# A change to a kernel

A Trainium2 kernel in Tile. Each change is traced through the code before it is run; then its result is given, and at the end why.

## The inputs

From the reference program:

~~~python
D_MODEL = 1024
BATCH = 1
SEQ = 256
DEPTH = 1
CHUNK = 64
Q_BLOCK = 128
RMS_EPS = 1e-6
ROPE_THETA = 10000.0
MAX_STREAM_OFFSET_CHUNKS = 512
DA_HEADS = 8
DA_HEAD_DIM = 64
DA_QK_WIDTH = DA_HEADS * 2 * DA_HEAD_DIM
DA_V_DIM = 2 * DA_HEAD_DIM
DA_V_WIDTH = DA_HEADS * DA_V_DIM
MLA_HEADS = 8
MLA_Q_RANK = 384
MLA_KV_RANK = 256
MLA_NOPE_DIM = 128
MLA_ROPE_DIM = 64
MLA_V_DIM = 128
MLA_QK_DIM = MLA_NOPE_DIM + MLA_ROPE_DIM
MLA_V_WIDTH = MLA_HEADS * MLA_V_DIM
IN_SPLITS = (DA_QK_WIDTH, DA_QK_WIDTH, DA_V_WIDTH, MLA_Q_RANK, MLA_KV_RANK, MLA_ROPE_DIM,
             D_MODEL, D_MODEL)
IN_COLS = sum(IN_SPLITS)
D_FF = ((8 * D_MODEL // 3 + 255) // 256) * 256
DEPTH_2 = 2
N_MIXERS = 2
N_RET_LAYERS = (DEPTH_2 + N_MIXERS - 1) // N_MIXERS
N_SB_LAYERS = DEPTH_2 // N_MIXERS
PLE_DIM = 256
D_FF_2 = 2816
FFN_RES_WEIGHT = 0.5
RET_HEADS = 4
RET_DK = D_MODEL // RET_HEADS
RET_QK = RET_HEADS * RET_DK
RET_DV = 2 * RET_DK
RET_V = RET_HEADS * RET_DV
RET_CHUNK = 128
def setup_inputs(seed=0):
    out = dict(first_inputs(seed))
    for name, value in second_inputs(seed + 1).items():
        if name != "x":
            out[name + "_2"] = value
    return out
def setup_inputs(seed=0):
    import zlib
    import numpy as np
    out = dict(_drawn_inputs(seed))
    spreads = {}
    factors = {'q_a_norm': 5.659,
     'kv_a_norm': 3.984,
     'lambda_q1': 2.746,
     'lambda_k1': 7.796,
     'lambda_q2': 8.0,
     'lambda_k2': 3.137,
     'da_subln': 4.724}
    for name, (base, spread) in spreads.items():
        noise = np.random.default_rng([zlib.crc32(name.encode()), seed]).standard_normal(out[name].shape)
        drawn = base * np.exp(spread * noise) if base else spread * noise
        out[name] = __import__('jax').numpy.asarray(drawn.astype(out[name].dtype))
    for name, factor in factors.items():
        out[name] = (out[name] * factor).astype(out[name].dtype)
    return out
~~~

## The kernel

This version passes the check below. Parts that the changes do not touch are left out, as marked.

~~~python
import math
from contextlib import ExitStack
import numpy as np
import concourse.bass as bass
import concourse.tile as tile
from concourse import mybir
from concourse._compat import with_exitstack
F32 = mybir.dt.float32
F32R = mybir.dt.float32r
I32 = mybir.dt.int32
AF = mybir.ActivationFunctionType
ALU = mybir.AluOpType
AX = mybir.AxisListType
PSUM = bass.MemoryType.PSUM
P = 128
T = 256
D = 1024
KT = D // P
# ... lines 19 to 22 left out
LAMBDA_INIT = 0.8 - 0.6 * math.exp(-0.3 * 0)
DA_SCALE = 64.0**-0.5
MLA_SCALE = 192.0**-0.5
SB_SCALE = 128.0**-0.5
MAGIC = 12582912.0
C1 = 6.28125
C2 = float(np.float32(math.floor((2 * math.pi - C1) * 2**20) / 2**20))
C3 = float(np.float32(2 * math.pi - C1 - C2))
PI_IN = 3.1415925
CHUNK = 2048
# ... lines 33 to 40 stand in the diff
FILL_STICK = (10, 10, 24)
TURN_AT = 3
WCOLS = 4204 * P
HIDDEN = ((0, 4), (4, 8), (8, 12), (12, 16), (16, 20), (20, 22))
R_MIX, R_FFN, R_G2 = 0, 1, 2
V_MIX_PRE, V_MIX_POST, V_FFN_PRE, V_FFN_POST = 0, 8, 16, 24
V_QA, V_KVA, V_SUBLN, V_GN, V_G2 = 32, 35, 37, 38, 54
NV = 54 + 2 * 8 * 8
K_ID, K_F1, K_F2, NK = 0, 128, 129, 130
K_TRI, K_M01, K_NEG, NKS = 0, 128, 256, 384
def constants():
# ... lines 52 to 56 left out
    for at in (192, 448):
        m[0, at : at + 64] = NEG
# ... lines 59 to 68 left out
    for h in range(4):
# ... lines 70 to 72 left out
        at = 256 * h
        d[:, at : at + P] = inner / 16.0
        d[:, at + P : at + 2 * P] = zeta[:, None] * xi[None, :] / 16.0
    return c, t, d, m
class Weights:
    def __init__(self):
        self.parts = []
    def __call__(self, at, n=P):
        for c0, c1, hi, lo in self.parts:
            if c0 <= at and at + n <= c1:
                return hi[:, at - c0 : at - c0 + n], lo[:, at - c0 : at - c0 + n]
        raise ValueError((at, n))
class Filler:
    def __init__(self):
        self.tasks, self.done = [], set()
    def add(self, key, task, when=lambda: True):
# ... lines 89 to 108 left out
    def until(self, key):
        while key not in self.done:
            assert self.step(), (key, [t[0] for t in self.tasks])
class Build:
    def __init__(self, ctx, tc, aps):
        self.ctx, self.tc, self.nc = ctx, tc, tc.nc
        self.aps = aps
        self.plan = []
        self.at = 0
# ... lines 118 to 123 left out
        self.sm = pool("sm", 2)
        self.tmp = pool("tmp", 2)
        self.psm = pool("psm", 4, space=PSUM)
        self.psa = pool("psa", 4, space=PSUM)
        self.filler, self.behind, self.late = Filler(), None, []
        self.later = None
    def chunk(self, blocks, each=None):
        nc = self.nc
        n = sum(len(cols) for _, _, _, cols in blocks)
        assert n <= CHUNK
        self.plan.append(blocks)
        r = self.raw.tile([P, CHUNK], F32, name="w_raw", tag="r")
        w = self.aps["w"][self.at : self.at + P * n].rearrange("(p n) -> p n", p=P)
        self.at += P * n
        if each is None:
            nc.sync.dma_start(r[:, :n], w)
        ends = np.cumsum([len(cols) for *_, cols in blocks]).tolist()
        pieces = -(-n // SUB)
        W, c0 = Weights(), 0
        for i in range(pieces):
            c1 = min(e for e in ends if e * pieces >= n * (i + 1))
            hi = self.hip.tile([P, SUB], F32R, name="w_hi", tag="a")
            lo = self.lop.tile([P, SUB], F32R, name="w_lo", tag="b")
            m = c1 - c0
            if each is not None:
                each(i)
                nc.sync.dma_start(r[:, c0:c1], w[:, c0:c1])
            nc.scalar.copy(hi[:, :m], r[:, c0:c1])
            nc.vector.tensor_sub(lo[:, :m], r[:, c0:c1], hi[:, :m].bitcast(F32))
            W.parts.append((c0, c1, hi, lo))
            c0 = c1
        return W
    def mm3(self, ps, w, x, start, stop):
        nc = self.nc
        mm = lambda a, b, **k: nc.tensor.matmul(ps, a, b, skip_group_check=True, **k)
        mm(w[0], x[0], start=start, stop=False)
        mm(w[0], x[1], start=False, stop=False)
        self.behind = mm(w[1], x[0], start=False, stop=stop).ins
    def mat(self, *a, **k):
        steps = self.mat_steps(*a, **k)
        while True:
            try:
                next(steps)
            except StopIteration as e:
                return e.value
    def mat_steps(self, specs, X, nk, each=None, then=None, avail=None):
        n = len(specs)
        mm = lambda *a, **k: self.nc.tensor.matmul(*a, skip_group_check=True, **k)
        ps = [self.main_ps() for _ in range(0, n, 2)]
        outs = [ps[i // 2][:, i % 2, :] for i in range(n)]
        steps = -(-nk * n * P // CHUNK)
        per = -(-nk // steps)
        for k0 in range(0, nk, per):
            ks = range(k0, min(nk, k0 + per))
            W = self.chunk([(name, lead, k, cols) for k in ks for name, lead, cols in specs], each)
            for k in ks:
                while avail is not None and avail() <= k:
                    yield 0
                hi, lo = X[0][:, k, :], X[1][:, k, :]
                w = [W(((k - k0) * n + i) * P) for i in range(n)]
                for i in range(n):
                    mm(outs[i], w[i][0], hi, start=k == 0 and i % 2 == 0, stop=False)
# ... lines 186 to 209 stand in the diff
        per = CHUNK // width
        for g in groups:
            at = {}
            for i in range(0, len(g), per):
                W = self.chunk([(name, lead, k, cols) for k in g[i : i + per] for name, lead, cols in parts])
                at.update({k: (W, x * width) for x, k in enumerate(g[i : i + per])})
            for b in range(2):
                if g is groups[0] and before[b] is not None:
                    before[b]()
                left = len(parts) * len(g)
                for j, (*_, cols) in enumerate(parts):
                    for k in g:
                        left -= 1
                        W, c = at[k]
                        x = tuple(t[:, k, b * P : (b + 1) * P] for t in X)
                        self.mm3(banks[b][j], x, W(c + starts[j], len(cols)), k == groups[0][0], k == groups[-1][-1])
                        if left == TURN_AT:
                            self.turn_at = self.behind
                yield b, g is groups[-1]
    def banks(self, pool, tag, n=512):
        return [[pool.tile([P, 512], F32, name="ps", tag=tag)[:, :n] for _ in range(2)] for _ in range(2)]
    def split(self, src, hi, lo, scale=None):
        nc = self.nc
        if scale is None:
            nc.scalar.copy(hi, src)
            nc.vector.tensor_sub(lo, src, hi.bitcast(F32))
        else:
            nc.scalar.activation(hi, src, AF.Copy, scale=scale)
            nc.vector.scalar_tensor_tensor(lo, src, scale, hi.bitcast(F32), op0=ALU.mult, op1=ALU.subtract)
    def sumsq(self, n, tile):
        nc = self.nc
        ss = self.psa.tile([P, 2], F32, name="ss", tag="a")
        acc = self.tmp.tile([P, T], F32, name="acc", tag="acc", bufs=1)
        for i in range(n):
            src = tile(i)
            sq = acc if i == 0 else self.tmp.tile([P, T], F32, name="sq", tag="sq")
            nc.scalar.activation(sq, src, AF.Square)
            if i:
                nc.gpsimd.tensor_add(acc, acc, sq)
            yield i, src
        for b in range(2):
            nc.tensor.matmul(
                ss[:, b : b + 1], acc[:, b * P : (b + 1) * P], self.ones[:, 0:1],
# ... lines 253 to 255 left out
    def power(self, v, n):
        r = self.sm.tile([P, n], F32, name="r", tag=f"r{n}", bufs=4)
        self.nc.gpsimd.tensor_tensor(r, v, self.mhalf[:, :n], op=ALU.pow)
        return r
    def rstd(self, n, scale=1.0):
        v = self.sm.tile([P, 2], F32, name="v", tag="v")
        self.nc.vector.tensor_scalar(v, self.ss, scale / n, EPS, op0=ALU.mult, op1=ALU.add)
        return self.power(v, 2)
    def bcast(self, r):
        nc = self.nc
        rb = self.psa.tile([P, T], F32, name="rb", tag="a")
        for b in range(2):
            nc.tensor.matmul(
                rb[:, b * P : (b + 1) * P], r[:, b : b + 1].to_broadcast([P, P]), self.ident, start=True, stop=True
            )
        return rb
    def bcast_sb(self, r, tag, out=None):
        rb = self.bcast(r)
        if out is None:
            out = self.sm.tile([P, T], F32, name="rbs", tag=tag, bufs=1)
        self.nc.scalar.copy(out, rb)
        return out
    def halves(self):
        return [self.act.tile([P, KT, T], F32R, name=f"x_{x}", tag=f"x{x}") for x in ("hi", "lo")]
    def prenorm(self, g):
        nc = self.nc
        hi, lo = self.halves()
        pieces = iter(range(KT))
        def each(_):
# ... lines 285 to 300 stand in the diff
                    nc.vector.tensor_scalar_mul(hi[:, k, :], pt[:, i, :], gk)
                else:
                    nc.scalar.activation(hi[:, k + i, :], pt[:, i, :], AF.Copy, scale=gk)
            for i in range(2):
                self.last = nc.vector.scalar_tensor_tensor(
# ... lines 306 to 311 stand in the diff
                self.norm(b, self.r, 1.0)
            yield
            with self.at_pe():
# ... lines 315 to 321 stand in the diff
        return self.power(v, 1)
    def end_tile(self, name, n):
        pool, tag = self.ends[name] if isinstance(self.ends, dict) else (self.ends, name)
        return pool.tile([P, n], F32, name=name, tag=tag)
    def square(self, src, out, scale):
        sq = self.tmp.tile([P, 512], F32, name="sq", tag="sq")
        self.nc.scalar.activation(sq, src, AF.Square, scale=scale, accum_out=out)
    def residual(self, b, srcs, gains, c, scale):
        nc = self.nc
        with self.urgent():
            s = self.sm.tile([P, 2], F32, name="s2", tag="s2")
            og = self.end_tile("og", D).rearrange("p (j n) -> p j n", j=2)
            for j, src in enumerate(srcs):
                self.square(src, s[:, j : j + 1], math.sqrt(c / D) / scale)
                if j:
                    r = self.rms(s, c)
                nc.vector.tensor_mul(og[:, j, :], src, gains[:, j * 512 : (j + 1) * 512])
            if scale != 1.0:
                r1, r = r, self.sm.tile([P, 1], F32, name="r1", tag="r1s")
                nc.vector.tensor_scalar_mul(r, r1, 1.0 / scale)
            for j in range(2):
                h = self.h[:, b, j * 512 : (j + 1) * 512]
                nc.vector.scalar_tensor_tensor(h, og[:, j, :], r, h, op0=ALU.mult, op1=ALU.add)
    def features(self, b, X, g, R, c):
        nc = self.nc
        with self.urgent():
            tiles = []
            for j in range(2):
                pt = self.psa.tile([P, 4, P], F32, name="xt", tag="a")
                with self.tc.issue_after(self.turn_at):
                    for i in range(4):
                        k = 4 * j + i
                        nc.tensor.transpose(pt[:, i, :], self.h[:, b, k * P : (k + 1) * P], self.ident)
                tiles += [(4 * j + i, pt[:, i, :]) for i in range(4)]
            half = lambda x, k: X[x][:, k, b * P : (b + 1) * P]
            for k, t in tiles:
                a = nc.scalar.activation(half(0, k), t, AF.Copy, scale=g[:, k : k + 1])
            for k, t in tiles:
                v = nc.vector.scalar_tensor_tensor(
                    half(1, k), t, g[:, k : k + 1], half(0, k).bitcast(F32), op0=ALU.mult, op1=ALU.subtract
                )
        self.late.append(lambda: self.behind_tiles(a.ins, v.ins, lambda: self.norm(b, R, c)))
# ... lines 364 to 377 left out
    def next_stage(self, g, c=1.0):
        X = self.halves()
        R = self.sm.tile([P, 2], F32, name="R", tag="R")
        return X, R, [lambda b=b: self.features(b, X, g, R, c) for b in range(2)]
    def gain_row(self, i):
        t = self.end_tile("gr", D)
        self.nc.gpsimd.dma_start(t, self.aps["rows"][i : i + 1, :].to_broadcast([P, D]))
        return t
    def end_stage(self, name, lead, Y, nk, row, c=1.0, first=None, pend=()):
        gains = self.gain_row(row)
        half = lambda j: (name, lead, range(j * 512, (j + 1) * 512))
        if first is None:
            parts, tail = [half(0), half(1)], 4
            banks = self.banks(self.psm, "m")
        else:
            parts, tail = [half(1)], 8
            new = [self.main_ps() for _ in range(2)]
            banks = [[t.rearrange("p a t -> p (a t)")] for t in new]
        per = CHUNK // (512 * len(parts))
        ks = list(range(nk))
        groups = [ks[i : min(i + per, nk - tail)] for i in range(0, nk - tail, per)] + [ks[nk - tail :]]
        pend = list(pend)
        for b, done in self.tokens(parts, Y, nk, banks, groups):
            while pend:
                pend.pop(0)()
            if done:
                self.residual(b, [first[b], banks[b][0]] if first else banks[b], gains, c, 1.0)
    def vec(self, at, n):
        return self.vecs[:, at : at + n]
    def scaled(self, at, n, c):
        t = self.const.tile([P, n], F32, name=f"g{at}", tag=f"g{at}")
        self.nc.vector.tensor_scalar_mul(t, self.vec(at, n), c)
        return t
    def setup(self):
        nc, const, aps = self.nc, self.const, self.aps
        self.h = self.act.tile([P, 2, D], F32, name="h", tag="h")
        self.h0 = self.h.rearrange("p b d -> p (b d)").rearrange("p (k t) -> p k t", k=KT)
        self.vecs = const.tile([P, NV], F32, name="vecs")
        self.kc = const.tile([P, NK], F32, name="kc")
        nc.scalar.dma_start(self.kc[:, :P], aps["kc"][:, :P])
        nc.scalar.dma_start(self.vecs[:, :KT], aps["vecs"][:, :KT])
        self.pos = self.tmp.tile([P, T], I32, name="pos", tag="s")
        self.lam = self.tmp.tile([P, 4 * 64], F32, name="lam", tag="s")
# ... lines 421 to 431 stand in the diff
        nc.sync.dma_start(self.pos, aps["pos1"].to_broadcast([P, T]))
        nc.sync.dma_start(self.vecs[:, KT:], aps["vecs"][:, KT:])
        nc.sync.dma_start(self.lam, aps["lam"].to_broadcast([P, 4 * 64]))
    def setup_more(self):
        nc, const, aps = self.nc, self.const, self.aps
        mk = self.tmp.tile([1, 4 * P], F32, name="mk", tag="sq")
        nc.gpsimd.dma_start(mk, aps["mk"])
        masks = self.rounded(const, "masks", mk)
        self.q0, self.k1 = masks[:, 0:P], masks[:, P:]
        self.cos1, self.sin1 = self.rope_table("1", self.pos, self.kc[:, K_F1 : K_F1 + 1], const)
        lt = self.lam
        pr = self.tmp.tile([P, 2, 64], F32, name="pr", tag="a")
        l4 = lt.rearrange("p (a b) -> p a b", a=4)
        nc.vector.tensor_mul(pr, l4[:, 0:2, :], l4[:, 2:4, :])
        sm = self.sm.tile([P, 2], F32, name="lsum", tag="v")
        nc.vector.tensor_reduce(sm, pr, axis=AX.X, op=ALU.add)
        le = self.sm.tile([P, 2], F32, name="lexp", tag="v")
        with self.tc.issue_after(self.last_sin):
            nc.scalar.activation(le, sm, AF.Exp)
        self.nlam = const.tile([P, 1], F32, name="nlam")
        nc.vector.tensor_sub(self.nlam, le[:, 1:2], le[:, 0:1])
        nc.vector.tensor_scalar_add(self.nlam, self.nlam, -LAMBDA_INIT)
    def rounded(self, pool, name, src):
        t = pool.tile(list(src.shape), F32R, name=name)
        self.nc.vector.tensor_copy(t, src)
        return t
    def rope_table(self, n, pos, freq, pool):
        nc, tmp = self.nc, self.tmp
        V = nc.vector
        t = lambda tag: tmp.tile([P, T], F32, name=f"t{tag}", tag=tag)
        ang, q = t("a"), t("t")
        V.tensor_scalar_mul(ang, pos, freq)
        V.tensor_scalar(q, ang, 1.0 / (2 * math.pi), MAGIC, op0=ALU.mult, op1=ALU.add)
        V.tensor_scalar_add(q, q, -MAGIC)
        for c in (C1, C2, C3):
            V.scalar_tensor_tensor(ang, q, -c, ang, op0=ALU.mult, op1=ALU.add)
        m = t("t")
        V.scalar_tensor_tensor(m, ang, -1.0, ang, op0=ALU.mult, op1=ALU.max)
        V.tensor_scalar(m, m, -1.0, math.pi / 2, op0=ALU.mult, op1=ALU.add)
# ... lines 471 to 486 left out
    def rope(self, ps, cs, out, stack=False):
        nc = self.nc
        c, s = cs
        wide = lambda a: a[:, None, :].to_broadcast([P, 2, T])
        t1 = self.ph.tile([P, 2, T], F32, name="t1", tag="ra")
        t2 = self.ph.tile([P, 2, T], F32, name="t2", tag="rb")
# ... lines 493 to 504 left out
    def main_ps(self):
        return self.psm.tile([P, 2, T], F32, name="ps", tag="m")
    def ffn(self, X, R, before, names, lead, row, c):
        nc = self.nc
        gate, up, down = names
        A = [self.big.tile([P, FF, T], F32R, name=f"a_{x}", tag=f"a{x}") for x in ("hi", "lo")]
        pend = []
        def hidden(m0, m1, b, banks):
# ... lines 513 to 517 left out
            def turned():
                pt = self.psa.tile([P, 4, P], F32, name="at", tag="a")[:, : m1 - m0, :]
                for i in range(m1 - m0):
                    nc.tensor.transpose(pt[:, i, :], a[:, i * P : (i + 1) * P], self.ident)
                self.split(pt, *[t[:, m0:m1, b * P : (b + 1) * P] for t in A])
            pend.append(turned)
        for m0, m1 in HIDDEN:
# ... lines 525 to 527 left out
            per = 4 if m0 == 0 or n < 512 else 2
# ... lines 529 to 535 left out
        with self.tc.tile_pool(name="ends", bufs=1) as self.ends:
            self.end_stage(down, lead, A, FF, row, c, pend=pend)
    def scores(self, Ss, parts):
        mm = self.nc.tensor.matmul
        with self.at_pe():
            for S in Ss:
                mm(S, self.q0, self.k1, start=True, stop=False, skip_group_check=True)
            for b in range(2):
                at = slice(0, P) if b == 0 else slice(P, 3 * P)
# ... lines 545 to 549 left out
    def softmax(self, Ss, scale):
        nc = self.nc
        n = len(Ss)
        cols = (slice(0, P), slice(P, 3 * P))
# ... lines 554 to 561 left out
        for e, S in enumerate(Ss):
            for b in range(2):
                i = slice(2 * e + b, 2 * e + b + 1)
                nc.scalar.activation(
                    p[:, e, cols[b]], S[:, cols[b]], AF.Exp, bias=nm[:, i], scale=scale, accum_out=sums[:, i]
                )
        rs = self.sm.tile([P, 4], F32, name="rs", tag="rs")
        nc.vector.reciprocal(rs[:, : 2 * n], sums[:, : 2 * n])
        return p, rs
    def transposed(self, p):
        nc = self.nc
        pt = self.psa.tile([P, 3 * P], F32, name="pt", tag="a")
        with self.at_pe():
            for b in range(3):
                nc.tensor.transpose(pt[:, b * P : (b + 1) * P], p[:, b * P : (b + 1) * P], self.ident)
        out = self.ph.tile([P, 3 * P], F32, name="pts", tag="pts", bufs=2)
        nc.scalar.copy(out, pt)
        return out
    def values(self, v, p):
        mm = self.nc.tensor.matmul
        o = self.psa.tile([P, T], F32, name="o", tag="a")
        with self.at_pe():
# ... lines 584 to 586 left out
    def token_steps(self, name, lead, X, nk, cols, avail=None):
        ps = [self.main_ps().rearrange("p a t -> p (a t)") for _ in range(2)]
        for k0 in range(0, nk, 4):
            ks = range(k0, min(nk, k0 + 4))
            W = self.chunk([(name, lead, k, cols) for k in ks])
            for j, k in enumerate(ks):
                while avail is not None and avail() <= k:
                    yield 0
                for b in range(2):
                    x = tuple(t[:, k, b * P : (b + 1) * P] for t in X)
                    self.mm3(ps[b], x, W(j * 512, 512), k == 0, k == nk - 1)
                yield 12
        return ps
    def urgent(self):
        return self.tc.high_priority(100)
    def at_pe(self):
        return self.tc.issue_after(self.behind)
    def values_out(self, v, c, r, pss):
        for b, ps in enumerate(pss):
# ... lines 606 to 636 stand in the diff
        cr1 = self.rope_scaled(self.cos1, self.sin1, rbs, mix, "1")
        kr = tile("kr")
        def latent(at, n, gv, tag):
            hi, lo = [tile(f"{tag}_{x}", dt=F32R, n=n) for x in "hl"]
            def part(k):
                self.split(zt[:, at + k, :], hi[:, k, :], lo[:, k, :], self.vec(gv + k, 1))
                return zt[:, at + k, :]
            for _ in self.sumsq(n, part):
                pass
            return (hi, lo), self.rstd(n * P)
        oa = [tile(f"oa_{x}", dt=F32R, n=KT) for x in "hl"]
        va = mix.tile([P, 2, D], F32, name="va", tag="va")
        gsub = self.scaled(V_SUBLN, 1, 1.0 - LAMBDA_INIT)
        F = self.filler = Filler()
        proj, S, T_, V = {}, {}, {}, {}
        count = {"S": 0, "V": 0, "O": 0}
# ... lines 653 to 663 stand in the diff
            proj[j] = tile("q", "q", 2), tile("k", "k", 2)
            for x in range(2):
                self.rope(ps[x], cr1, proj[j][x], True)
        def da_scores(h):
            q, k = proj[h // 2]
            Ss = [self.psa.tile([P, 3 * P], F32, name="S", tag="a") for _ in range(2)]
            row = lambda t, e: t[64 * e : 64 * e + 64, h % 2, :]
            self.scores(Ss, [[(row(q, e), row(k, e))] for e in range(2)])
            p, rs = self.softmax(Ss, DA_SCALE)
            nc.vector.tensor_scalar_mul(rs[:, 2:4], rs[:, 2:4], self.nlam)
            for b, c in enumerate((slice(0, P), slice(P, 3 * P))):
                nc.vector.tensor_scalar_mul(p[:, 0, c], p[:, 0, c], rs[:, b : b + 1])
                nc.vector.scalar_tensor_tensor(
                    p[:, 0, c], p[:, 1, c], rs[:, 2 + b : 3 + b], p[:, 0, c], op0=ALU.mult, op1=ALU.add
                )
            return p
        def da_out(h, pt):
            o = self.psa.tile([P, 2, P], F32, name="o", tag="a")
            v = va[:, :, h * P : (h + 1) * P]
            with self.at_pe():
                for b, i, j in ((0, 0, 0), (1, 1, 0), (1, 2, 1)):
                    nc.tensor.matmul(o[:, b, :], pt[:, i * P : (i + 1) * P], v[:, j, :], start=j == 0, stop=j == b)
            oo = self.ph.tile([P, 2, P], F32, name="oo", tag="oo", bufs=2)
            v = self.sm.tile([P, 2], F32, name="vs", tag="vs")
            for b in range(2):
                sq = self.ph.tile([P, P], F32, name="sq2", tag="sq2", bufs=2)
                nc.scalar.activation(sq, o[:, b, :], AF.Square, accum_out=v[:, b : b + 1])
            v2 = self.sm.tile([P, 2], F32, name="v2", tag="v2")
            nc.vector.tensor_scalar(v2, v, 1.0 / P, EPS, op0=ALU.mult, op1=ALU.add)
# ... lines 693 to 696 left out
        def da_features(h, oo):
            pt = self.psa.tile([P, T], F32, name="ot", tag="a")
            with self.at_pe():
                for b in range(2):
                    nc.tensor.transpose(pt[:, b * P : (b + 1) * P], oo[:, b, :], self.ident)
            self.split(pt, oa[0][:, h, :], oa[1][:, h, :], gsub)
        vb = mix.tile([P, 2, D], F32, name="vb", tag="vb")
        ob, qr = [], {}
        def mla_key():
            cols = [("w_in", (0,), [c0 + i % 32 for i in range(P)]) for c0 in (3712, 3744)]
            self.rope((yield from self.mat_steps(cols, X, KT))[0], cr1, kr, True)
        def mla_rope(t):
            half = lambda o: ("w_uq", (0,), [(4 * t + h) * 192 + 128 + o + i for h in order for i in range(32)])
            ps = (yield from self.mat_steps([half(0), half(32)], CQ, 3))[0]
            qr[t] = tile("qr", f"qr{t}")
            self.rope(ps, crq, qr[t], True)
        def mla_values(c):
            cols = [(4 * c + h) * 256 + 128 + i for h in range(4) for i in range(P)]
            self.values_out(vb, c, rkv, (yield from self.token_steps("w_ukv", (0,), CKV, 2, cols)))
        def mla_proj(j):
            out = []
            for name, width, nk, XX, rr, tag in (("w_uq", 192, 3, CQ, rq, "q"), ("w_ukv", 256, 2, CKV, rkvb, "k")):
                cols = [range(h * width, h * width + P) for h in (2 * j, 2 * j + 1)]
                ps = (yield from self.mat_steps([(name, (0,), c) for c in cols], XX, nk))[0]
                out.append(tile(tag, tag, 2))
                nc.vector.tensor_mul(out[-1], ps, wide(rr, 2))
            proj[4 + j] = out
        def mla_scores(h):
            q, k = proj[4 + h // 2]
            i, base = h % 4 // 2, 64 * (h % 2)
            Ss = [self.psa.tile([P, 3 * P], F32, name="S", tag="a")]
            rows = slice(base, base + 64)
            self.scores(Ss, [[(q[:, h % 2, :], k[:, h % 2, :]), (qr[h // 4][rows, i, :], kr[rows, i, :])]])
            p, rs = self.softmax(Ss, MLA_SCALE)
            for b, c in enumerate((slice(0, P), slice(P, 3 * P))):
                nc.vector.tensor_scalar_mul(p[:, 0, c], p[:, 0, c], rs[:, b : b + 1])
            return p
        def mla_out(h, pt):
            if not ob:
# ... lines 736 to 753 stand in the diff
        F.add("p1", da_proj(1))
        F.add("va1", da_values(1))
        CQ, rq = latent(0, 3, V_QA, "cq")
        F.fill(FILL_LATENTS[0])
        CKV, rkv = latent(3, 2, V_KVA, "ckv")
        F.fill(FILL_LATENTS[1])
# ... lines 760 to 766 stand in the diff
        F.add("p3", da_proj(3), pair(3))
        F.add("r0", mla_rope(0), pair(3))
        F.add("p4", mla_proj(0), pair(4))
        F.add("vb0", mla_values(0), pair(4))
        F.add("r1", mla_rope(1), pair(5))
        F.add("p5", mla_proj(1), pair(5))
# ... lines 773 to 781 stand in the diff
            F.until(f"p{h // 2}")
            if h >= 8:
                F.until("kr")
                F.until(f"r{(h - 8) // 4}")
            with self.urgent():
                S[h] = da_scores(h) if h < 8 else mla_scores(h - 8)
            count["S"] += 1
        scores(0)
        for h in range(16):
            a, b, c = FILL_DA if h < 8 else FILL_MLA
            F.fill(a)
            if 0 < h <= 8:
                with self.urgent():
                    da_features(h - 1, V[h - 1])
                count["O"] += 1
            if h < 15:
                scores(h + 1)
            F.fill(b)
            with self.urgent():
                pt = self.transposed(S[h][:, 0, :])
            F.fill(c)
            if h < 8:
                F.until(f"va{h // 4}")
                with self.urgent():
# ... lines 806 to 825 stand in the diff
            u = [up.tile([P, 16, T], F32R, name=f"u_{x}") for x in "hl"]
            with tc.tile_pool(name="ret", bufs=1) as rt:
                self.ph = rt
                first = self.ret_heads(rt, X, R, before, u)
            with tc.tile_pool(name="ends", bufs=1) as self.ends:
                self.end_stage("ret_w_out_2", (0,), u, 16, row, first=first)
    def first_half(self, name, Y, nk, avail):
        return (yield from self.token_steps(name, (0,), Y, nk, range(512), avail))
    def ret_heads(self, rt, X, R, before, u):
        nc = self.nc
        spec = lambda c0: ("ret_w_in_2", (0,), range(c0, c0 + P))
        F = self.filler = Filler()
        qk, v, sg, s, on = {}, {}, {}, {}, {}
        count = {"T": 0}
        def turned(h, ps):
            qk[h] = [rt.tile([P, 2, T], F32, name=x, tag=x, bufs=2) for x in "qk"]
            for x in range(2):
                self.rope(ps[x], turn, qk[h][x])
        def proj(h):
            cols = [spec(base + h * 256 + o) for base in (0, 1024) for o in (0, P)]
            turned(h, (yield from self.mat_steps(cols, X, KT)))
        def vcols(h):
            return range(2048 + h * 512, 2048 + (h + 1) * 512)
        def values(h):
            values_out(h, (yield from self.token_steps("ret_w_in_2", (0,), X, KT, vcols(h))))
        def values_out(h, ps):
            v[h] = [rt.tile([P, 2, 512], F32R, name=f"v_{x}", tag=f"v_{x}", bufs=2) for x in "hl"]
            for b, p in enumerate(ps):
                self.split(p, v[h][0][:, b, :], v[h][1][:, b, :], R[:, b : b + 1])
        def gate(h):
            cols = range(4096 + h * 512, 4096 + (h + 1) * 512)
            ps = yield from self.token_steps("ret_w_in_2", (0,), X, KT, cols)
            sg[h] = rt.tile([P, 2, 512], F32, name="sg", tag="sg")
            for b in range(2):
                nc.scalar.activation(sg[h][:, b, :], ps[b], AF.Silu, scale=R[:, b : b + 1])
# ... lines 861 to 863 left out
        first = []
        def out_first():
            first.extend((yield from self.first_half("ret_w_out_2", u, 16, lambda: count["T"])))
        def scores(h):
            q, k = qk[h]
            S = self.psa.tile([P, 3 * P], F32, name="S", tag="a")
# ... lines 870 to 882 left out
        def outputs(h):
# ... lines 884 to 886 left out
            behind = self.behind
# ... lines 888 to 905 left out
        def features(h, i):
            pt = self.psa.tile([P, T], F32, name="ot", tag="a")
# ... lines 908 to 915 left out
        for _ in self.tokens(parts, X, KT, [[p] for p in v0], groups, before):
            self.settle()
        ps = self.mat([spec(base + o) for base in (0, 1024) for o in (0, P)], X, KT)
        values_out(0, v0)
        self.rbs = self.bcast_sb(R, "rbs")
# ... lines 921 to 945 left out
    def stick(self, X, R, before, row):
        nc, tc = self.nc, self.tc
        spec = lambda c0: ("sb_w_in_2", (0,), range(c0, c0 + P))
        with tc.tile_pool(name="stick", bufs=1) as sp:
# ... lines 950 to 962 left out
            qk, z, count = {}, {}, {"V": 0}
# ... lines 964 to 966 left out
            first = []
# ... lines 968 to 973 left out
            def scores(h):
                q = qk[h]
                S = self.psa.tile([P, W3], F32, name="S", tag="a")
# ... lines 977 to 1019 left out
            self.rbs = self.bcast_sb(R, "rbs")
# ... lines 1021 to 1040 left out
            with tc.tile_pool(name="ends", bufs=1) as self.ends:
                self.end_stage("sb_w_out_2", (0,), oT, KT, row, first=first)
    def embed_in(self, i):
        pt = self.tmp.tile([P, SUB], F32, name="pt", tag="sq")
        self.nc.gpsimd.dma_start(pt, self.aps["pT"][:, i * 2 * T : (i + 1) * 2 * T])
        self.split(pt, *self.pe)
    def embed(self, i, e):
        nc = self.nc
        hi, lo = [t.rearrange("p (k t) -> p k t", k=2) for t in self.pe]
        parts = [("ple_w_proj_2", (i,), range(j * 512, (j + 1) * 512)) for j in range(2)]
        banks = self.banks(self.psa, "a")
        for b, _ in self.tokens(parts, (hi, lo), 2, banks, [[0, 1]]):
            for j in range(2):
                nc.scalar.copy(e[:, b, j * 512 : (j + 1) * 512], banks[b][j])
    def ple(self, i, X, R, before, e, row, out=None):
        with self.tc.tile_pool(name="ends", bufs=1) as self.ends:
            self.ple_gate(i, X, R, before, e, row, out)
    def ple_gate(self, i, X, R, before, e, row, out):
# ... lines 1059 to 1063 left out
        for b, done in self.tokens(parts, X, KT, banks, groups, before):
# ... lines 1065 to 1076 left out
            if out is not None:
                for j in range(2):
                    at = slice(j * 512, (j + 1) * 512)
                    nc.sync.dma_start(out[:, b, at], self.h[:, b, at])
    def run(self):
# ... lines 1082 to 1095 left out
        for i in range(2):
# ... lines 1097 to 1099 left out
            mixer = self.stick if i else self.retention
# ... lines 1101 to 1113 left out
def laid_out(plan, inputs):
    flat = np.empty(WCOLS * P, np.float32)
    at = 0
# ... lines 1117 to 1120 left out
        for name, lead, k, cols in blocks:
# ... lines 1122 to 1130 left out
def kernel(**inputs):
# ... lines 1132 to 1154 left out
    aps = {
        k: nc.dram_tensor(f"in_{k}", v.shape, mybir.dt.from_np(v.dtype), kind="ExternalInput").ap()
        for k, v in arrays.items()
    }
    aps["w"] = nc.dram_tensor("in_w", (WCOLS * P,), F32, kind="ExternalInput").ap()
    aps["out"] = nc.dram_tensor("out_0", (P, KT * T), F32, kind="ExternalOutput").ap()
# ... lines 1161 to 1166 left out
~~~

## The check

Each version is built for the chip and then run in the instruction-level simulator with its race detector on. The run must end, and the outputs must be finite and agree with the reference within bounds. A version can fail by a data race, a semaphore race, a deadlock, NaN or inf, wrong values, a read of memory that it has not written, or a refusal by the build. The simulator fills memory that was never written with NaN and refuses most reads of bytes that still belong to an earlier tile. Tile gives a tile its slot at its first write; tiles of one tag take their slots in the order in which the code first writes them, while other ready work may be reordered; a deadlock over slots is found when the kernel is built. The race detector takes semaphore waits and drains, with what follows from them, as order. Queue order serves between TensorE's matmuls and transposes, except in the row-tile case below; on another engine it does not order a compute instruction's write after an earlier compute instruction's read, whatever the distance. It also counts as data races, when nothing orders them, two engines on one PSUM bank and 32-partition quadrant, reads included; two matmuls from different row tiles of one tiling mode into one bank and quadrant; and two Pool instructions in which different Q7 cores both read or both write the same 16 partitions, the cores being counted from each operand's start partition. A wait on an engine's compute instruction covers its earlier compute instructions. Most reads of SBUF or PSUM bytes last written under another tensor's name are refused, padding included.

## Change 1, to the kernel above

~~~diff
--- before.py
+++ after.py
@@ -33,8 +33,7 @@
 SUB = 512
 WB = 12
 REST_AT = 7
-WARM = 8
-NORM_AT = {1: (2, 4), 4: (7,)}
+WARM = (8, 5)
 FILL_LATENTS = (24, 28)
 FILL_DA, FILL_MLA = (30, 48, 26), (8, 10, 10)
 FILL_RET = (30, 40)
@@ -186,24 +185,10 @@
                     mm(outs[i], w[i][1], hi, start=False, stop=False)
                 for i in range(n):
                     self.behind = mm(outs[i], w[i][0], lo, start=False, stop=k == nk - 1).ins
-                if then is not None and k in NORM_AT[n]:
-                    next(then, None)
+                if then is not None:
+                    then(k)
                 yield 3 * n
         return ps
-    def columns(self, name, X, nk, first):
-        spec = lambda m: (name, (0,), range(m * P, (m + 1) * P))
-        for m in range(4):
-            yield m, first[m // 2][:, m % 2, :]
-        per = max(1, CHUNK // (nk * P))
-        for m in range(4, KT):
-            i = (m - 4) % per
-            if i == 0:
-                W = self.chunk([(*spec(x)[:2], k, spec(x)[2]) for x in range(m, m + per) for k in range(nk)])
-            ps = self.main_ps()[:, 0, :]
-            for k in range(nk):
-                x = (X[0][:, k, :], X[1][:, k, :])
-                self.mm3(ps, W((i * nk + k) * P), x, k == 0, k == nk - 1)
-            yield m, ps
     def tokens(self, parts, X, nk, banks, groups, before=(None, None)):
         width = sum(len(cols) for *_, cols in parts)
         starts = np.cumsum([0] + [len(cols) for *_, cols in parts]).tolist()
@@ -285,16 +270,20 @@
             i = next(pieces)
             if i == REST_AT:
                 self.loads()
-            if i >= KT // 2:
-                return
-            k = 2 * i
-            at = slice(k * P, (k + 2) * P)
-            nc.sync.dma_start(self.h[:, :, at], self.aps["x"].rearrange("p (b d) -> p b d", b=2)[:, :, at])
+            if i % 2 == 0:
+                at = slice(i * P, (i + 2) * P)
+                nc.sync.dma_start(self.h[:, :, at], self.aps["x"].rearrange("p (b d) -> p b d", b=2)[:, :, at])
+                if i == 0:
+                    turned(0)
+        def turned(k):
             pt = self.psa.tile([P, 2, T], F32, name="xt", tag="a")
             for i in range(2):
                 for b in range(2):
                     src = self.h[:, b, (k + i) * P : (k + i + 1) * P]
-                    nc.tensor.transpose(pt[:, i, b * P : (b + 1) * P], src, self.ident)
+                    self.behind = nc.tensor.transpose(pt[:, i, b * P : (b + 1) * P], src, self.ident).ins
+            if k == 0:
+                with self.at_pe():
+                    self.dummies(WARM[1])
             for i in range(2):
                 gk = g[:, k + i : k + i + 1]
                 if k + i == 0:
@@ -306,6 +295,10 @@
                     lo[:, k + i, :], pt[:, i, :], g[:, k + i : k + i + 1], hi[:, k + i, :].bitcast(F32),
                     op0=ALU.mult, op1=ALU.subtract,
                 ).ins
+        def behind(k):
+            if k % 2 == 0 and k + 2 < KT:
+                with self.at_pe(), self.urgent():
+                    turned(k + 2)
         def rest():
             self.r = self.sm.tile([P, 2], F32, name="R", tag="R")
             for b in range(2):
@@ -315,7 +308,7 @@
                 rb = self.bcast(self.r)
             self.rbs = self.sm.tile([P, T], F32, name="rbs", tag="rbs", bufs=1)
             nc.scalar.copy(self.rbs, rb)
-        return (hi, lo), rest(), each
+        return (hi, lo), rest(), each, behind
     def rms(self, sums, c):
         v = self.sm.tile([P, 1], F32, name="v1", tag="v1")
         self.nc.vector.tensor_scalar(v, sums[:, 0:1], sums[:, 1:2], c * EPS, op0=ALU.add, op1=ALU.add)
@@ -421,11 +414,13 @@
         self.ident = self.kc[:, K_ID : K_ID + P]
         self.ones = const.tile([P, P], F32, name="ones")
         nc.vector.memset(self.ones, 1.0)
-        dummy = self.psa.tile([P, P], F32, name="dummy", tag="a")
-        for _ in range(WARM):
-            nc.tensor.matmul(dummy, self.ones, self.ones, start=True, stop=True)
+        self.dummies(WARM[0])
         self.mhalf = const.tile([P, 2], F32, name="mhalf")
         nc.vector.memset(self.mhalf, -0.5)
+    def dummies(self, n):
+        dummy = self.psa.tile([P, P], F32, name="dummy", tag="a")
+        for _ in range(n):
+            self.nc.tensor.matmul(dummy, self.ones, self.ones, start=True, stop=True)
     def loads(self):
         nc, aps = self.nc, self.aps
         nc.sync.dma_start(self.kc[:, P:], aps["kc"][:, P:])
@@ -606,31 +601,33 @@
             self.nc.vector.tensor_scalar_mul(v[:, b, c * 512 : (c + 1) * 512], ps, r[:, b : b + 1])
     def first(self):
         nc, tc = self.nc, self.tc
-        X, rest, each = self.prenorm(self.vec(V_MIX_PRE, 8))
+        X, rest, *opening = self.prenorm(self.vec(V_MIX_PRE, 8))
         with tc.tile_pool(name="mix", bufs=1) as mix:
             self.ph = mix
-            merged = self.mixer(mix, X, rest, each)
-            self.ends = {"og": (mix, "oa_h"), "gr": (mix, "ta")}
-            self.end_stage("w_o", (0,), merged, KT, R_MIX)
+            merged, pend = self.mixer(mix, X, rest, *opening)
+            self.ends = {"og": (mix, "oa_h"), "gr": (mix, "oa_l")}
+            self.end_stage("w_o", (0,), merged, KT, R_MIX, pend=pend)
         return self.next_stage(self.vec(V_FFN_PRE, 8))
-    def mixer(self, mix, X, rest, each):
+    def mixer(self, mix, X, rest, each, behind):
         nc = self.nc
         w_in = lambda c0: ("w_in", (0,), range(c0, c0 + P))
         wide = lambda a, n: a[:, None, :].to_broadcast([P, n, T])
         order = (0, 2, 1, 3)
         tile = lambda name, tag=None, bufs=None, dt=F32, n=2: mix.tile([P, n, T], dt, name=name, tag=tag or name, bufs=bufs)
-        ta, tb = tile("ta", n=KT), self.h0
-        zt = tb
-        z4 = self.mat([w_in(3072 + i * P) for i in range(4)], X, KT, each=each)
-        def then():
-            after = self.last
-            next(rest)
-            yield
-            next(rest, None)
-            with self.tc.issue_after(after):
-                self.setup_more()
-        (z5,) = self.mat([w_in(3072 + 4 * P)], X, KT, then=then())
+        zt = self.h0
+        ta, tb = mix.tile([P, 2, D], F32, name="ta", tag="ta"), self.h
+        z4 = self.mat([w_in(3072 + i * P) for i in range(4)], X, KT, each=each, then=behind)
+        def then(k):
+            if k == 2:
+                next(rest)
+            elif k == 4:
+                next(rest, None)
+                with self.tc.issue_after(self.last):
+                    self.setup_more()
+        (z5,) = self.mat([w_in(3072 + 4 * P)], X, KT, then=then)
         r, rbs = self.r, self.rbs
+        rh = self.sm.tile([P, 2], F32, name="rh", tag="rh", bufs=1)
+        nc.vector.tensor_scalar_mul(rh, r, 0.5)
         for i in range(2):
             nc.vector.tensor_mul(zt[:, 2 * i : 2 * i + 2, :], z4[i], wide(rbs, 2))
         nc.vector.tensor_mul(zt[:, 4, :], z5[:, 0, :], rbs)
@@ -653,11 +650,10 @@
         def da_values(c):
             cols = range(2048 + c * 512, 2048 + (c + 1) * 512)
             self.values_out(va, c, r, (yield from self.token_steps("w_in", (0,), X, KT, cols)))
-        def gates(dst, c0, m):
-            ps = (yield from self.mat_steps([w_in(c0 + i * P) for i in (m, m + 1)], X, KT))[0]
-            z = self.tmp.tile([P, 2, T], F32, name="z", tag="gu")
-            nc.vector.tensor_mul(z, ps, wide(rbs, 2))
-            nc.scalar.activation(dst[:, m : m + 2, :], z, AF.Tanh, scale=0.5)
+        def gates(dst, c0, c):
+            cols = range(c0 + c * 512, c0 + (c + 1) * 512)
+            for b, ps in enumerate((yield from self.token_steps("w_in", (0,), X, KT, cols))):
+                nc.scalar.activation(dst[:, b, c * 512 : (c + 1) * 512], ps, AF.Tanh, scale=rh[:, b : b + 1])
         def da_proj(j):
             half = lambda base, o: ("w_in", (0,), [base + (4 * j + s) * 64 + o + i for s in order for i in range(32)])
             ps = yield from self.mat_steps([half(base, o) for base in (0, 1024) for o in (0, 32)], X, KT)
@@ -736,18 +732,16 @@
                 ob[:] = [self.act.tile([P, KT, T], F32R, name=f"ob_{x}", tag=f"x{x}") for x in ("hi", "lo")]
             o = self.values(vb[:, :, h * P : (h + 1) * P], pt)
             self.split(o, ob[0][:, h, :], ob[1][:, h, :])
-        def proj_a(m):
-            cols = [("w_proj_a", (0,), range(x * P, (x + 1) * P)) for x in range(m, m + 4)]
-            ps = yield from self.mat_steps(cols, oa, KT)
-            for x in range(2):
-                g = ta[:, m + 2 * x : m + 2 * x + 2, :]
-                nc.vector.scalar_tensor_tensor(g, g, 1.0, ps[x], op0=ALU.add, op1=ALU.mult)
+        def proj_a(c):
+            cols = range(c * 512, (c + 1) * 512)
+            for b, ps in enumerate((yield from self.token_steps("w_proj_a", (0,), oa, KT, cols))):
+                g = ta[:, b, c * 512 : (c + 1) * 512]
+                nc.vector.scalar_tensor_tensor(g, g, 1.0, ps, op0=ALU.add, op1=ALU.mult)
         first_b = []
         def proj_b():
             while not ob:
                 yield 0
-            cols = [("w_proj_b", (0,), range(x * P, (x + 1) * P)) for x in range(4)]
-            first_b.extend((yield from self.mat_steps(cols, ob, KT, avail=lambda: count["V"] - 8)))
+            first_b.extend((yield from self.first_half("w_proj_b", ob, KT, lambda: count["V"] - 8)))
         F.add("p0", da_proj(0))
         F.add("va0", da_values(0))
         F.until("va0")
@@ -760,7 +754,7 @@
         rq = self.bcast_sb(rq, "cq")
         rkvb = self.bcast_sb(rkv, "ckv")
         crq = self.rope_scaled(self.cos1, self.sin1, rq, mix, "q")
-        g = iter([gates(d, c0, m) for d, c0 in ((ta, 3776), (tb, 4800)) for m in range(0, KT, 2)])
+        g = iter([gates(d, c0, m) for d, c0 in ((ta, 3776), (tb, 4800)) for m in range(2)])
         pair = lambda j: lambda: count["S"] >= 2 * (j - 1)
         F.add("p2", da_proj(2), pair(2))
         F.add("kr", mla_key())
@@ -773,9 +767,9 @@
         F.add("vb1", mla_values(1), pair(5))
         F.add("p6", mla_proj(2), pair(6))
         F.add("p7", mla_proj(3), pair(7))
-        for i in range(8):
+        for i in range(4):
             F.add(f"g{i}", next(g))
-        for m in (0, 4):
+        for m in range(2):
             F.add("pa", proj_a(m), lambda: count["O"] == 8)
         F.add("pb", proj_b())
         def scores(h):
@@ -806,20 +800,35 @@
                     V[h] = da_out(h, pt)
             else:
                 F.until(f"vb{(h - 8) // 4}")
-                F.until("g7")
+                F.until("g3")
                 with self.urgent():
                     mla_out(h - 8, pt)
             count["V"] += 1
         F.until("pb")
         mhi, mlo = [mix.tile([P, KT, T], F32R, name=f"m_{x}", tag=t) for x, t in (("h", "va"), ("l", "vb"))]
-        for m, ps in self.columns("w_proj_b", ob, KT, first_b):
-            t = self.tmp.tile([P, T], F32, name="t", tag="t")
-            nc.vector.scalar_tensor_tensor(t, tb[:, m, :], 1.0, ps, op0=ALU.add, op1=ALU.mult)
-            t2 = self.tmp.tile([P, T], F32, name="mt", tag="a")
-            nc.vector.tensor_add(t2, t, ta[:, m, :])
-            self.split(t2, mhi[:, m, :], mlo[:, m, :], 0.5)
+        def merged(c, pss):
+            for b, ps in enumerate(pss):
+                a, z = [t[:, b, c * 512 : (c + 1) * 512] for t in (ta, tb)]
+                nc.vector.scalar_tensor_tensor(z, z, 1.0, ps, op0=ALU.add, op1=ALU.mult)
+                nc.vector.tensor_add(a, a, z)
+        def turned(c, b):
+            pt = self.psa.tile([P, 4, P], F32, name="mt", tag="a")
+            for i in range(4):
+                nc.tensor.transpose(pt[:, i, :], ta[:, b, (4 * c + i) * P : (4 * c + i + 1) * P], self.ident)
+            self.split(pt, *[t[:, 4 * c : 4 * c + 4, b * P : (b + 1) * P] for t in (mhi, mlo)], 0.5)
+        merged(0, first_b)
+        pend = [lambda c=c, b=b: turned(c, b) for c in range(2) for b in range(2)]
+        steps = self.token_steps("w_proj_b", (0,), ob, KT, range(512, D))
+        while True:
+            try:
+                next(steps)
+            except StopIteration as stop:
+                merged(1, stop.value)
+                break
+            if len(pend) > 2:
+                pend.pop(0)()
         nc.gpsimd.dma_start(self.h, self.aps["x"].rearrange("p (b d) -> p b d", b=2))
-        return mhi, mlo
+        return (mhi, mlo), pend
     def retention(self, X, R, before, row):
         tc = self.tc
         with tc.tile_pool(name="ret_u", bufs=1) as up:
~~~

### Trace

1. Hunks in order.
   - Constants: `WARM = (8, 5)`; `NORM_AT` goes.
   - `mat_steps`: `then(k)` is called after every k; `columns` goes.
   - `prenorm.each`: x loads on even i, two 128-column blocks each; `turned(0)` is called at i = 0, through a psa tile tagged "a".
   - `behind(k)`: calls `turned(k + 2)`. `prenorm` returns it as a fourth item.
   - `dummies`: a psa tile "a", 8 or 5 matmuls.
   - `first`: `gr` moves to tag "oa_l"; `pend` goes to `end_stage`.
   - `mixer`: `ta` and `tb` become [P, 2, D], with `tb = self.h`; new `rh`.
   - `gates`, `proj_a`, `proj_b`: token-major, on psm tag "m".
   - Tail: `merged`, `turned(c, b)` into tags "va" and "vb", `pend`, then the reload of `self.h`.

2. Constants and removed names. The only printed user of `NORM_AT` was the replaced line, and the printed caller of `columns` is replaced too. In `mat_steps` the callable is `then(k)`; both callers in the diff pass functions, and the default is None. This closes.

3. Calls of `each` in the z4 product. n = 4, nk = 8, so `steps = -(-8*4*128 // 2048)` = 2 and `per` = 4. The k0 = 0 chunk has 4·4·128 = 2048 columns and `pieces` = 2048/512 = 4. So `each` runs four times there, with `next(pieces)` giving 0, 1, 2, 3. The k0 = 4 chunk gives 4, 5, 6, 7. Eight values match `iter(range(KT))`, and `REST_AT = 7` falls on the last one, so the iterator does not run out.

4. What the first chunk loads. At i = 0, `at = slice(0, 256)`: blocks 0 and 1 of both token halves. At i = 2, `at = slice(256, 512)`: blocks 2 and 3. At i = 1 and i = 3 nothing is loaded. Columns 512 to 1023 have no load yet. They come at i = 4 (512 to 767) and i = 6 (768 to 1023), both inside the second `chunk` call.

5. What the transposes read, by k.
   - k = 0: `behind(0)` calls `turned(2)`, which reads columns 256 to 511. They were loaded at i = 2.
   - k = 1: nothing.
   - k = 2: `k % 2 == 0 and k + 2 < KT` holds, so `turned(4)` runs. It reads `self.h[:, b, (4 + i) * P : ...]`, columns 512 to 767 for both b.
   - k = 3: nothing.

   Only then does the k loop end and k0 become 4, when `self.chunk(..., each)` issues the i = 4 load. Does something earlier write columns 512 to 767?

6. Search for a writer. `self.h` is created in `setup` as a tile in the act pool; the printed setup lines load `kc` and `vecs` and set `ones` and `mhalf`, none of them `h`. The old `each` loaded at `k = 2 * i` for i = 0 to 3, so all four pairs were issued within the first chunk; the new one spreads them over eight calls. `loads()` touches `kc`, `pos`, `vecs` and `lam`, and runs at i = 7 in any case. The `zt = self.h0` writes come after z5. No printed line writes those columns before `turned(4)`.

7. Can scheduling save the order? Dependencies are taken from the accesses as the code issues them. The read at k = 2 precedes the i = 4 DMA, so the DMA is ordered after the read as a write after a read. `self.at_pe()` and `self.urgent()` add an edge behind a matmul and a priority; neither ties the transpose to a load not yet issued. The slot of `h` exists from its i = 0 write, so the read reaches bytes in it that hold nothing written.

8. The other late call. At k = 4 the second chunk has issued i = 4 and i = 6, so `turned(6)` reads loaded columns 768 to 1023. k = 6 gives 8, which is not below KT. Only pair 4 and 5 is early. Its `hi` and `lo` slices feed the k = 4 and k = 5 matmuls, so the bad contents would enter z4 and every later projection from X.

9. Remaining places, norms: `then(2)` and `then(4)` advance `rest` as the old generator did. `rh` is [P, 2], and the token index is on partitions in `ps`, so `scale=rh[:, b : b + 1]` is a legal [P, 1] operand. ScalarE may read PSUM by the Trainium skill's PSUM page. The product 0.5·r·ps agrees with the old tanh argument.

10. Tail layout. `proj_a` and `first_half` give [P, 512] per b. `merged` forms (tanh + 1)·ps plus `ta`. `turned(c, b)` transposes four blocks into a 2 KiB bank, scaled by 0.5 in `split`. The reload of `self.h` follows the last reads of `tb` in `merged(1, ...)`. Later readers then see x.

11. Pending transposes against `end_stage`. `token_steps` yields eight times. The guard `len(pend) > 2` pops (0, 0) and (0, 1), leaving c = 1. `per` = 2048/1024 = 2 and the tail is 4, so groups are [0, 1], [2, 3], [4..7]. The first yield comes after group [0, 1] with b = 0, which needs k below 4 only; the c = 1 transposes are then issued before k = 4 to 7. Does `gr` land on something live? It takes "oa_l", last read by `proj_a`, while `ta` stays untouched for the pending transposes. This closes.

12. PSUM slots. `first_b` holds two of the four "m" slots, and the second half takes the other two, after `merged(0, first_b)` is issued. `end_stage` needs four, released by both `merged` calls. No cycle appears on the printed lines.

13. Weighing. The tail rework closes on steps 10 to 12. The opening does not: `turned(4)` is issued at k = 2, while the load of columns 512 to 767 belongs to the second weight chunk. This holds on every schedule and is met very early. The forecast is a failure by reading part of `h` that was never written; any NaN later would be its consequence.

Verdict before the run: it reads memory that it has not written, or goes out of bounds (chance of passing: 4 in 100).

### Result

The version produced NaN or inf.

~~~text
NonfiniteError: xt_193 has 32768 nan elements, 100%
~~~

## Trying a fix

Step 5 found it: `xt_193` is the `xt` tile of `turned(4)`, and 32768 = 128 · 256 is one wholly NaN `pt[:, i, :]`. A repair can issue the load of columns 512 to 767 before `behind(2)`; `each` can do so within the first chunk.

~~~diff
--- before.py
+++ after.py
@@ -271,6 +271,6 @@
             if i == REST_AT:
                 self.loads()
-            if i % 2 == 0:
-                at = slice(i * P, (i + 2) * P)
+            if i < KT // 2:
+                at = slice(2 * i * P, (2 * i + 2) * P)
                 nc.sync.dma_start(self.h[:, :, at], self.aps["x"].rearrange("p (b d) -> p b d", b=2)[:, :, at])
                 if i == 0:
~~~

Calls 0 to 3 of `each` now load all eight column blocks in the first chunk, so `turned(2)`, `turned(4)` and `turned(6)` each follow their load in the code. The `xt` and `dummy` tiles still rotate through four one-bank slots and none waits on a later one. The remaining risk is a second fault in the reworked gates, `merged` or pending transposes, partly behind left-out lines; their printed order and tag sizes close. Chance of passing: 86 in 100.

The patched version passed the check.

The run confirms that issuing the load of columns 512 to 767 within the first chunk cures the fault, and the rest of the change passes with it; the patched version was not run on a chip. It gives up the spreading of the x loads over both chunks, since all four are again issued in calls 0 to 3. By the printed order, moving the third load alone to i = 3 should mend it too, since the fourth, at i = 6, already precedes `turned(6)`; that version was not run.

## Why change 1 failed

A read takes what earlier instructions in the code have written, and a load issued after it is ordered behind it. That rule comes from the code's order of issue, and the NaN fill is stated in the check. Before the change, `each` issued each pair's load directly before that pair's transposes, in the same call.

A chip would be harmed too: the transpose would take whatever SBUF held, since the load is issued later. This was not run.

The trace in hindsight. The cause was reached but the outcome was named wrongly. Steps 3 to 5 decided it: four `each` calls per chunk, the load at i = 4, the read at k = 2.

Step 13 expected "a failure by reading part of `h` that was never written", with NaN only as a later consequence. The reported failure was the NaN itself; no refusal of a read was shown.

Step 6 rests partly on left-out lines, among them those of `run`; the results support it. The doubts of steps 9 to 12 are closed for the simulator by the patched version, which keeps those lines.

To carry over. When loads are spread over chunk callbacks and their reads are moved into a k loop, list callback index against k and check that each block's load is issued before its read.
